# Hybrid block of softmax attention and gated linear attention

A Trainium2 kernel in raw Bass, and a series of changes to it. Each change is traced through the code, then its result is given.

The kernel works on 4096 rows as 32 blocks of 128, in two phases, each with its own `nc.Block` and its own SBUF buffers. The first phase splits the input weights into high and low fp16 parts, then runs `steps`, a software pipeline in which the engines project block t while they finish attention and gated linear attention for block t - 1; the split activations go out to `hts` and `ots`. The second phase loads these back and runs `stepsb`, which forms gates, merges the two branches, applies the output projection, adds the residual and normalises. All five engines trace the same step function shape: a few steps with integer t, a `Fori` loop over pairs of steps, and a tail. Order between and within engines comes from semaphores whose counts are computed from t, while `proj`, `vbuf`, `xin` and `hT` alternate by parity.

## The inputs

The reference program's inputs, by name, type and shape:

~~~text
x: float32 [1, 4096, 1024]
positions: int32 [1, 4096]
g_in: float32 [1, 1024]
w_in: float32 [1, 1024, 4880]
w_alpha_up: float32 [1, 16, 256]
b_alpha: float32 [1, 256]
attn_sinks: float32 [1, 8]
g_gla_norm: float32 [1, 512]
w_out_a: float32 [1, 512, 1024]
w_out_b: float32 [1, 512, 1024]
w_o: float32 [1, 1024, 1024]
g_final: float32 [1024]
~~~

## The kernel

This version passes the check below. Parts that the changes do not touch are left out, as marked.

~~~python
from contextlib import ExitStack
import numpy as np
import concourse.bass as bass
from concourse import mybir
ALU = mybir.AluOpType
ACT = mybir.ActivationFunctionType
AX = mybir.AxisListType
F32 = mybir.dt.float32
F16 = mybir.dt.float16
I32 = mybir.dt.int32
U32 = mybir.dt.uint32
RMAX = bass.bass_isa.ReduceOp.max
P = 128
D = 1024
KT = D // P
SEQ = 4096
NBLK = SEQ // P
HEADS, KVH, HD = 8, 2, 64
GRP = HEADS // KVH
HALF = HD // 8
THETA = 500000.0
BH, BK, BV = 4, 64, 128
RANK = 16
CH = 64
EPS = 1e-6
NEG = -1e30
BIG_ARG = 40.0
MAGIC = 12582912.0
ROPE_OPS = 18
QC, KC, VC, ZAC = 0, 512, 640, 768
QBC, KBC, VBC, ZBC, ALC = 1280, 1536, 1792, 2304, 2816
NA = ALC + RANK
CHUNKS = [(c, min(c + 512, NA)) for c in range(0, NA, 512)]
NCH = len(CHUNKS)
GATE0 = NCH
OUTA, OUTB = GATE0 + 4, GATE0 + 5
WO0 = GATE0 + 6
NW = WO0 + 2
def two_pi_parts():
# ... lines 40 to 46 left out
    return parts + [float(np.float32(rest))]
def need(eng, sem, n):
    if isinstance(n, int) and n <= 0:
        return
    eng.wait_ge(sem, n)
def hybrid_block(nc, x, positions, g_in, w_in, w_alpha_up, b_alpha, attn_sinks, g_gla_norm,
                 w_out_a, w_out_b, w_o, g_final, out):
    with ExitStack() as ctx:
        def sb(name, shape, dt=F32, stack=ctx):
            return stack.enter_context(nc.sbuf_tensor(name, shape, dt))
        def sem(name):
            return ctx.enter_context(nc.semaphore(name))
        bank = [ctx.enter_context(nc.psum_tensor(f"bank{i}", [P, 512], F32)) for i in range(8)]
        hts = nc.dram_tensor("hts", [NBLK, P, 2 * KT * P], F16, kind="Internal").ap()
        ots = nc.dram_tensor("ots", [NBLK, P, 2 * KT * P], F16, kind="Internal").ap()
# ... lines 62 to 88 left out
        def gla_gain(n):
            return [ggla[:, k:k + 1] for k in range(BH)] if n == OUTB else None
        def prep_gains(n):
            if n < OUTA:
                return [gin[:, k:k + 1] for k in range(KT)]
            return gla_gain(n)
# ... lines 95 to 107 left out
        def shaped(tile, n):
            k, w = chunk_source(n).shape[1:]
            return tile[:, 0:k * w].rearrange("p (k n) -> p k n", k=k)
        class Prep:
            def __init__(self, lo, hi, stage, dest):
                self.lo, self.hi, self.stage, self.dest = lo, hi, stage, dest
                self.gained = [n for n in range(NW) if prep_gains(n)]
            def load(self, sp, n):
                need(sp, s_wlo, n - 1)
                sp.dma_start(shaped(self.stage[n % 2], n), chunk_source(n)).then_inc(s_raw[n % 2], 16)
            def raw_here(self, eng, n):
                eng.wait_ge(s_raw[n % 2], 16 * (n // 2 + 1))
            def gain(self, act, n):
                gains = prep_gains(n)
# ... lines 122 to 136 left out
            def over_partitions(self, pool, n):
                pool.wait_ge(s_wmax, n + 1)
                pool.partition_all_reduce(wall[:, n:n + 1], wmax[:, n:n + 1], P, RMAX).then_inc(s_wall, 1)
            def scales(self, dve, n):
                c = slice(n, n + 1)
                dve.wait_ge(s_wall, n + 1)
                dve.tensor_scalar(wpow[:, c], wall[:, c], 1e-30, None, ALU.max).then_inc(s_wsm, 1)
                dve.wait_ge(s_wsm, 4 * n + 1)
                dve.tensor_scalar(wpow[:, c].bitcast(U32), wpow[:, c].bitcast(U32), 0x7F800000, None,
                                  ALU.bitwise_and).then_inc(s_wsm, 1)
                dve.wait_ge(s_wsm, 4 * n + 2)
                dve.tensor_scalar(wscale[:, c], wpow[:, c], 2.0 ** -10, None, ALU.mult).then_inc(s_wsm, 1)
                dve.wait_ge(s_wsm, 4 * n + 3)
                dve.reciprocal(winv[:, c], wscale[:, c]).then_inc(s_wsm, 1)
            def split_hi(self, act, n):
                act.wait_ge(s_wsm, 4 * n + 4)
                if not prep_gains(n):
                    self.raw_here(act, n)
                hi, _ = self.dest(n)
                act.activation(hi, shaped(self.stage[n % 2], n), ACT.Copy,
                               scale=winv[:, n:n + 1]).then_inc(s_whi, 1)
            def split_lo(self, dve, n):
                dve.wait_ge(s_whi, n + 1)
                hi, lo = self.dest(n)
                dve.scalar_tensor_tensor(lo, shaped(self.stage[n % 2], n), winv[:, n:n + 1], hi,
                                         ALU.mult, ALU.subtract).then_inc(s_wlo, 1)
            def on_sync(self, sp):
                for n in range(self.lo, self.hi):
                    self.load(sp, n)
            def on_scalar(self, act):
                for n in range(self.lo, self.hi + 1):
                    if n < self.hi:
                        self.gain(act, n)
                    if n > self.lo:
                        self.split_hi(act, n - 1)
# ... lines 172 to 179 left out
            def on_gpsimd(self, pool):
                for n in range(self.lo, self.hi):
                    self.over_partitions(pool, n)
        def rsqrt_start(dve, s_ss, n, s_v, total, v, width):
            need(dve, s_ss, n)
            dve.tensor_scalar(v, total, 1.0 / width, EPS, ALU.mult, ALU.add).then_inc(s_v, 1)
        def rsqrt_table(act, s_v, n, s_t, k, v, ln, y):
            need(act, s_v, n)
            act.activation(ln, v, ACT.Ln).then_inc(s_t, 1)
            need(act, s_t, k + 1)
            act.activation(y, ln, ACT.Exp, scale=-0.5).then_inc(s_t, 1)
# ... lines 191 to 199 left out
        with ExitStack() as actx:
            def sa(name, shape, dt=F32):
                return sb(name, shape, dt, actx)
# ... lines 203 to 272 left out
            oinv = sa("oinv", [P, 2])
            opow = sa("opow", [P, 2])
            tick = sa("tick", [P, 2])
            ang = brn[:, 0:256]
            pos_i = arena[:, 1, 1024:1024 + NBLK].bitcast(I32)
            pos_f = arena[:, 1, 1056:1056 + NBLK]
            s_x = [sem("x_even"), sem("x_odd")]
            s_xss = sem("x_square_sum")
# ... lines 281 to 289 left out
            s_evD = sem("evac_by_vector")
            s_vb = sem("v_kept")
            s_rm = sem("rope_products")
            s_rp = sem("roped")
# ... lines 294 to 331 left out
            s_slt = sem("silu_tables")
            s_sll = sem("silu_softplus")
            s_sle = sem("silu_sigmoid")
            s_sl = sem("silu")
            s_br = sem("branches_normed")
            s_gat = sem("branches_gated")
            s_om = sem("out_maxima")
            s_o16 = sem("out_split")
            s_otr = sem("out_transposed")
            s_oT = sem("oT_copied")
            s_ost = sem("oT_stored")
            s_rope = sem("rotary_angles")
            s_trig = sem("rotary_tables")
            s_zero = sem("cleared")
            def dest_a(n):
                a, b = CHUNKS[n]
                return wh[:, :, a:b], wl[:, :, a:b]
            prep = Prep(0, NCH, [arena[:, 0, :], arena[:, 1, :]], dest_a)
            def steps(eng, step):
                for t in range(4):
                    step(t, t // 2, t % 2)
                with eng.Fori(0, (NBLK - 6) // 2) as i:
                    for u in range(2):
                        step(i * 2 + (4 + u), i + 2, u)
                for t in range(NBLK - 2, NBLK + 2):
                    step(t, t // 2, t % 2)
            def known(t):
                return isinstance(t, int)
            def has_front(t):
                return not known(t) or t < NBLK
            def has_xprep(t):
                return not known(t) or t + 1 < NBLK
            def has_back(t):
                return not known(t) or 1 <= t <= NBLK
            def has_turn(t):
                return not known(t) or 2 <= t <= NBLK + 1
            block = actx.enter_context(nc.Block())
            @block.sync
            def _(sp):
                def load_x(n, h, u):
                    need(sp, s_x16, (n - 1) * 2)
                    sp.dma_start(xin[u][:, :], x[bass.ds(n * P, P), :]).then_inc(s_x[u], 16)
# ... lines 374 to 381 left out
                prep.load(sp, 0)
                sp.wait_ge(s_trig, 2)
                for n in range(1, NCH):
                    prep.load(sp, n)
                def step(t, h, u):
                    if not known(t) or t + 2 < NBLK:
                        load_x(t + 2, h + 1, u)
                    if has_xprep(t):
                        need(sp, s_hT, (t + 2) * 2)
                        sp.dma_start(hts[bass.ds(t + 1, 1)].rearrange("a p n -> (a p) n"),
                                     hT[1 - u][:, :, :, :].rearrange("p a k t -> p (a k t)")
                                     ).then_inc(s_hst[1 - u], 16)
                    if has_turn(t):
                        need(sp, s_oT, (t - 1) * 2)
                        sp.dma_start(ots[bass.ds(t - 2, 1)].rearrange("a p n -> (a p) n"),
                                     oT[:, :, :, :].rearrange("p a k t -> p (a k t)")
                                     ).then_inc(s_ost, 16)
                sp.wait_ge(s_hT, 2)
                sp.dma_start(hts[0], hT[0][:, :, :, :].rearrange("p a k t -> p (a k t)")).then_inc(s_hst[0], 16)
                steps(sp, step)
                for s, n in ((s_hst[0], NBLK // 2), (s_hst[1], NBLK // 2), (s_ost, NBLK)):
                    sp.wait_ge(s, 16 * n)
            @block.gpsimd
            def _(pool):
# ... lines 406 to 415 left out
                    pool.affine_select(out=m[:, :], in_=m[:, :], compare_op=op, fill=0.0, base=0,
                                       pattern=[[-sign, P]], channel_multiplier=sign).then_inc(s_msk, 1)
                pool.memset(q1[:, :, :, :], 0.0).then_inc(s_zero, 1)
                pool.memset(q5[:, :, :, :], 0.0).then_inc(s_zero, 1)
                pool.memset(state[:, :, :, :], 0.0).then_inc(s_zero, 1)
                pool.memset(att[:, :, :], 0.0).then_inc(s_zero, 1)
                pool.memset(carry[:, :, :], 0.0).then_inc(s_zero, 1)
                pool.memset(seg[:, :, :], 1.0).then_inc(s_zero, 1)
                pool.wait_ge(s_zero, 6)
                pool.memset(seg[:, :, 0:1], 0.0).then_inc(s_zero, 1)
                prep.on_gpsimd(pool)
                def step(t, h, u):
                    if not has_back(t):
                        return
                    b, pr = t - 1, proj[1 - u]
                    pool.wait_ge(s_evA, t * 3)
                    pool.wait_ge(s_evD, t * 3)
                    need(pool, s_pvo, b)
                    pool.wait_ge(s_trig, 2)
                    qk = pr[:, 0:VC].rearrange("p (h d) -> p h d", d=HD)
                    x1, x2 = qk[:, :, 0:HALF], qk[:, :, HALF:2 * HALF]
                    c = cosT[:, bass.ds(b, 1), :].broadcast_to([P, HEADS + KVH, HALF])
                    s = sinT[:, bass.ds(b, 1), :].broadcast_to([P, HEADS + KVH, HALF])
                    for n, (a, f) in enumerate(((x1, c), (x2, s), (x2, c), (x1, s))):
                        pool.tensor_tensor(rt[:, n], a, f, ALU.mult).then_inc(s_rm, 1)
                    pool.tensor_copy(vbuf[1 - u][:, :], pr[:, VC:VC + P]).then_inc(s_vb, 1)
                    need(pool, s_rm, t * 4)
                    pool.tensor_tensor(x1, rt[:, 0], rt[:, 1], ALU.subtract).then_inc(s_rp, 1)
                    pool.tensor_tensor(x2, rt[:, 2], rt[:, 3], ALU.add).then_inc(s_rp, 1)
                    need(pool, s_sle, t)
                    pool.tensor_tensor(sil[:, 0:512], sil[:, 0:512], pr[:, ZAC:ZAC + 512], ALU.mult).then_inc(s_sl, 1)
                    pool.tensor_tensor(sil[:, 512:], sil[:, 512:], pr[:, ZBC:ZBC + 512], ALU.mult).then_inc(s_sl, 1)
                steps(pool, step)
            @block.scalar
            def _(act):
                def x_squares(n, h, u):
                    need(act, s_x[u], 16 * h + 16)
                    act.activation(junk[:, :], xin[u][:, :], ACT.Square, accum_out=ss[:, :]).then_inc(s_xss, 1)
                def x_table(n):
                    rsqrt_table(act, s_xv, n + 1, s_xt, n * 2, var[:, :], lnv[:, :], y0[:, :])
                def x_evac(n, h, u):
                    need(act, s_xtr, n + 1)
                    need(act, s_pj, (n - 1) * NCH)
                    need(act, s_hst[u], 16 * h)
                    for a in range(2):
                        act.activation(hT[u][:, a].rearrange("p k t -> p (k t)"),
                                       bank[2 + a][:, :].bitcast(F16), ACT.Copy).then_inc(s_hT, 1)
# ... lines 463 to 476 left out
                act.wait_ge(s_rope, 2 + 2 * ROPE_OPS + 3)
                act.activation(sinT[:, :, :].rearrange("p n i -> p (n i)"), ang, ACT.Sin).then_inc(s_trig, 1)
                act.activation(cosT[:, :, :].rearrange("p n i -> p (n i)"), brn[:, 256:512],
                               ACT.Sin).then_inc(s_trig, 1)
                x_squares(0, 0, 0)
                x_table(0)
# ... lines 483 to 485 left out
                def step(t, h, u):
                    b, pr = t - 1, proj[1 - u]
                    back = has_back(t)
                    if has_xprep(t):
# ... lines 490 to 493 left out
                    if back:
# ... lines 495 to 516 left out
                        act.activation(es[:, :], dsk[:, :], ACT.Exp).then_inc(s_es, 1)
                        for hd in range(HEADS):
                            act.activation(scs[:, hd, :], scs[:, hd, :], ACT.Exp, bias=nm[:, hd:hd + 1],
                                           scale=HD ** -0.5, accum_out=rsum[:, hd:hd + 1]).then_inc(s_ex, 1)
                        need(act, s_dif, b * 4 + 4)
                        need(act, s_gq, b * 8)
# ... lines 523 to 532 left out
                        need(act, s_ost, (t - 2) * 16)
                        for a in range(2):
                            act.activation(oT[:, a].rearrange("p k t -> p (k t)"),
                                           bank[2 + a][:, :].bitcast(F16), ACT.Copy).then_inc(s_oT, 1)
                    if has_front(t):
                        evac(t, u, 4)
                    if back:
                        need(act, s_kt, t)
                        act.activation(k2[:, :, :].rearrange("p a t -> p (a t)"), bank[4][:, 0:256],
                                       ACT.Copy).then_inc(s_k2, 1)
                    if has_xprep(t):
                        x_evac(t + 1, h + u, 1 - u)
                    if back:
                        need(act, s_go, t)
                        act.activation(og[:, :, :].rearrange("p h v -> p (h v)"), bank[5][:, :],
                                       ACT.Copy).then_inc(s_og, 1)
                        need(act, s_og, t)
                        for hd in range(BH):
                            act.activation(junk[:, hd * BV:(hd + 1) * BV], og[:, hd, :], ACT.Square,
                                           accum_out=ss4[:, hd:hd + 1]).then_inc(s_gss, 1)
                        rsqrt_table(act, s_gv, t, s_gt, b * 2, var4[:, :], ln4[:, :], y4[:, :])
                steps(act, step)
            @block.tensor
            def _(pe):
                def turn16(tile, s_in, n_in):
                    need(pe, s_in, n_in)
                    for a in range(2):
                        dst = bank[2 + a][:, :].bitcast(F16)
                        for k in range(KT):
                            last = pe.transpose(dst[:, k * P:(k + 1) * P], tile[:, a, k * P:(k + 1) * P],
                                                ident16[:, :])
                    return last
                def chunk(t, u, c):
                    a, b = CHUNKS[c]
                    if c == 0:
                        need(pe, s_hT, (t + 1) * 2)
                    if known(t) and t == 0:
# ... lines 570 to 581 left out
                    last.then_inc(s_pj, 1)
                def qk_turn(t, b, pr):
                    need(pe, s_rp, t * 2)
                    need(pe, s_k2, b)
                    for j in range(GRP):
                        last = pe.transpose(bank[4][:, j * P:(j + 1) * P], pr[:, j * P:(j + 1) * P], ident[:, :])
                    last.then_inc(s_t1, 1)
                    need(pe, s_og, b)
                    pe.transpose(bank[5][:, 0:P], pr[:, KC:KC + P], ident[:, :])
                    pe.transpose(bank[5][0:RANK, P:2 * P], pr[:, ALC:NA], ident[:, :]).then_inc(s_t1, 1)
                    need(pe, s_st, b * 4)
                    for j in range(4):
                        last = pe.transpose(bank[6][:, j * P:(j + 1) * P], pr[:, QBC + j * P:QBC + (j + 1) * P],
                                            ident[:, :])
                    last.then_inc(s_t1, 1)
# ... lines 597 to 644 left out
                def values(t, b, u):
# ... lines 646 to 661 left out
                    last.then_inc(s_kt, 1)
                def gla_out(t, b, pr):
                    need(pe, s_am, t)
                    need(pe, s_st, b * 4)
# ... lines 666 to 681 left out
                turn16(x16, s_x16, 2).then_inc(s_xtr, 1)
                def step(t, h, u):
                    b, pr = t - 1, proj[1 - u]
                    front, back = has_front(t), has_back(t)
                    if front:
                        chunk(t, u, 0)
                    if back:
                        if known(t) and b == 0:
                            pe.wait_ge(s_const, 16 * 6)
                            pe.wait_ge(s_zero, 7)
                        qk_turn(t, b, pr)
                    if front:
                        chunk(t, u, 1)
                    if back:
                        logits(t, b)
                        if known(t) and b == 0:
                            scores0(t)
                        else:
                            scores(t, b, u)
                    if front:
                        chunk(t, u, 2)
                    if has_turn(t):
                        need(pe, s_zs, min(t, NBLK) * 2 if known(t) else t * 2)
                        need(pe, s_oT, (t - 2) * 2)
                        turn16(o16, s_o16, (t - 1) * 4).then_inc(s_otr, 1)
                    if front:
                        chunk(t, u, 3)
                    if back:
                        probs_turn(t, b)
                        gla_scores(t, b)
                    if front:
                        chunk(t, u, 4)
                    if back:
                        values(t, b, u)
                    if has_xprep(t):
                        if has_turn(t):
                            need(pe, s_oT, (t - 1) * 2)
                        elif back:
                            need(pe, s_zs, t * 2)
                        else:
                            need(pe, s_hT, 2)
                        turn16(x16, s_x16, (t + 2) * 2).then_inc(s_xtr, 1)
                    if front:
                        chunk(t, u, 5)
                    if back:
                        gla_out(t, b, pr)
                steps(pe, step)
            @block.vector
            def _(dve):
                count = [0]
                def link(ins):
                    ins.then_inc(s_rope, 1)
                    count[0] += 1
                    dve.wait_ge(s_rope, count[0])
# ... lines 736 to 740 left out
                for i in range(HALF):
                    ins = dve.tensor_scalar(a3[:, :, i], pos_f, float(inv_freq[i]), None, ALU.mult)
                link(ins)
                turn = [brn[:, 256 * i:256 * (i + 1)] for i in range(1, 4)]
# ... lines 745 to 747 left out
                for _ in range(2):
                    link(dve.tensor_scalar(n0, ang, float(1 / (2 * np.pi)), None, ALU.mult))
                    link(dve.tensor_scalar(n2, n0, 2.0 ** -22, MAGIC, ALU.mult, ALU.add))
                    link(dve.tensor_scalar(n2, n2, MAGIC, None, ALU.subtract))
                    link(dve.scalar_tensor_tensor(n0, n2, -2.0 ** 22, n0, ALU.mult, ALU.add))
                    link(dve.tensor_scalar(n1, n0, 2.0 ** -11, MAGIC, ALU.mult, ALU.add))
                    link(dve.tensor_scalar(n1, n1, MAGIC, None, ALU.subtract))
                    link(dve.scalar_tensor_tensor(n0, n1, -2.0 ** 11, n0, ALU.mult, ALU.add))
                    link(dve.tensor_scalar(n0, n0, MAGIC, None, ALU.add))
                    link(dve.tensor_scalar(n0, n0, MAGIC, None, ALU.subtract))
                    for c in (c1, c2, c3):
                        for n, w in ((n2, 2.0 ** 22), (n1, 2.0 ** 11), (n0, 1.0)):
# ... lines 760 to 765 left out
                def x_start(n):
                    rsqrt_start(dve, s_xss, n + 1, s_xv, ss[:, :], var[:, :], D)
                def x_split(n, u):
                    rsqrt_newton(dve, s_xt, n * 2, s_xn, n * 4, var[:, :], y0[:, :], nt[:, 0:1], rstd[:, :])
                    need(dve, s_xn, n * 4 + 4)
                    need(dve, s_xtr, n)
                    dve.tensor_scalar(x16[:, 0], xin[u][:, :], rstd[:, 0:1], None, ALU.mult).then_inc(s_x16, 1)
                    need(dve, s_x16, n * 2 + 1)
                    dve.scalar_tensor_tensor(x16[:, 1], xin[u][:, :], rstd[:, 0:1], x16[:, 0], ALU.mult,
                                             ALU.subtract).then_inc(s_x16, 1)
                def evac(t, u, c):
                    a, b = CHUNKS[c]
                    dve.wait_ge(s_pj, t * NCH + (c + 1))
                    if c == 1:
                        need(dve, s_inc, t - 1)
                        need(dve, s_gat, t - 1)
                    dve.tensor_scalar(proj[u][:, a:b], bank[1][:, 0:b - a], wscale[:, c:c + 1], None,
                                      ALU.mult).then_inc(s_evD, 1)
                dve.memset(tick[:, :], 0.0)
                x_start(0)
                x_split(0, 0)
                prep.on_vector(dve)
                def wait_carrier():
                    dve.tensor_copy(tick[:, 0:1], tick[:, 1:2])
                def softmax_shift(t, b, first):
                    for g in range(KVH):
                        hs = slice(g * GRP, (g + 1) * GRP)
                        if first:
                            dve.memset(scs[:, hs, :], NEG).then_inc(s_pv0, 1)
                        need(dve, s_pv0, t * 2 - 1 + g)
                        need(dve, s_sc, b * 4 + 1 + 2 * g)
                        wait_carrier()
                        dve.copy_predicated(scs[:, hs, :],
                                            tri[:, :].bitcast(U32).unsqueeze(1).broadcast_to([P, GRP, P]),
                                            bank[(4, 6)[g]][:, :].rearrange("p (h k) -> p h k", h=GRP)
                                            ).then_inc(s_sel, 1)
                        need(dve, s_sel, b * 2 + 1 + g)
                        dve.tensor_reduce(mx[:, hs], scs[:, hs, :], AX.X, ALU.max).then_inc(s_mx, 1)
                    need(dve, s_mx, t * 2)
                    dve.scalar_tensor_tensor(mm[:, :], mx[:, :], HD ** -0.5, sinks[:, :], ALU.mult,
                                             ALU.max).then_inc(s_sm, 1)
                    need(dve, s_sm, b * 3 + 1)
                    dve.tensor_scalar(nm[:, :], mm[:, :], -1.0, None, ALU.mult).then_inc(s_sm, 1)
                    dve.tensor_tensor(dsk[:, :], sinks[:, :], mm[:, :], ALU.subtract).then_inc(s_sm, 1)
                def gate_sums(t, b):
                    need(dve, s_spt, b * 2 + 2)
                    dve.scalar_tensor_tensor(gsp, sp_, -1.0, zs, ALU.mult, ALU.min).then_inc(s_sp, 1)
                    need(dve, s_sp, t)
                    dve.tensor_tensor_scan(cum[:, :, :, :].rearrange("p a b c -> p (a b c)"),
                                           seg[:, :, :].rearrange("p a c -> p (a c)"), gsp, 0.0,
# ... lines 816 to 860 left out
                def step(t, h, u):
                    b, pr = t - 1, proj[1 - u]
                    front, back = has_front(t), has_back(t)
                    first = known(t) and b == 0
                    if has_xprep(t):
                        x_start(t + 1)
                    if back:
# ... lines 868 to 880 left out
                        for n, c in enumerate((ZAC, ZBC)):
                            dve.scalar_tensor_tensor(sil[:, n * 512:(n + 1) * 512], pr[:, c:c + 512], -1.0,
                                                     sil[:, n * 512:(n + 1) * 512], ALU.mult,
                                                     ALU.max).then_inc(s_sll, 1)
# ... lines 885 to 888 left out
                    if back:
                        need(dve, s_z, t)
                        for p in range(2):
                            dve.tensor_scalar(zs[:, p * P:(p + 1) * P], bank[2][:, p * P:(p + 1) * P],
                                              bal[:, p:p + 1], None, ALU.add).then_inc(s_zs, 1)
                        need(dve, s_zs, t * 2)
                        dve.tensor_scalar(sp_, zs, -1.0, BIG_ARG, ALU.mult, ALU.min).then_inc(s_spm, 1)
# ... lines 896 to 901 left out
                        need(dve, s_den, b * 2 + 1)
                        dve.reciprocal(rden[:, :], den[:, :]).then_inc(s_den, 1)
                        probs_mask(t, b)
                        need(dve, s_at, t)
# ... lines 906 to 920 left out
                    if back:
                        need(dve, s_inc, t)
                        for p in range(2):
                            for hh in range(2):
                                r = slice(hh * BK, (hh + 1) * BK)
                                dve.scalar_tensor_tensor(
                                    state[r, p, hh, :], state[r, p, hh, :],
                                    e3[r, p * P + P - 1:p * P + P],
                                    bank[6][r, p * 256 + hh * BV:p * 256 + (hh + 1) * BV],
                                    ALU.mult, ALU.add).then_inc(s_st, 1)
                        rsqrt_start(dve, s_gss, t * 4, s_gv, ss4[:, :], var4[:, :], BV)
                        rsqrt_newton(dve, s_gt, b * 2, s_gn, b * 4, var4[:, :], y4[:, :], nt4[:, :], r4[:, :])
                        need(dve, s_gn, t * 4)
                        dve.tensor_tensor(brn[:, 512:].rearrange("p (h d) -> p h d", h=BH), og[:, :, :],
                                          r4[:, :].unsqueeze(2).broadcast_to([P, BH, BV]),
                                          ALU.mult).then_inc(s_br, 1)
                        need(dve, s_br, t * 2)
                        need(dve, s_sl, t * 2)
                        dve.tensor_tensor(brn, brn, sil, ALU.mult).then_inc(s_gat, 1)
                        need(dve, s_gat, t)
                        b2 = brn.rearrange("p (a n) -> p a n", a=2)
                        osc = oscale[:, bass.ds(b, 1), :].rearrange("p a b -> p (a b)")
                        dve.tensor_reduce(omax[:, :], b2, AX.X, ALU.max, apply_absolute_value=True
                                          ).then_inc(s_om, 1)
                        need(dve, s_om, b * 5 + 1)
                        dve.tensor_scalar(omax[:, :], omax[:, :], 1e-30, None, ALU.max).then_inc(s_om, 1)
                        need(dve, s_om, b * 5 + 2)
                        dve.tensor_scalar(omax[:, :].bitcast(U32), omax[:, :].bitcast(U32), 0x7F800000, None,
                                          ALU.bitwise_and).then_inc(s_om, 1)
                        need(dve, s_om, b * 5 + 3)
                        dve.tensor_scalar(opow[:, :], omax[:, :], 2.0 ** -10, None, ALU.mult).then_inc(s_om, 1)
                        need(dve, s_om, b * 5 + 4)
                        dve.tensor_copy(osc, opow[:, :])
                        dve.reciprocal(oinv[:, :], opow[:, :]).then_inc(s_om, 1)
                        need(dve, s_om, t * 5)
                        need(dve, s_otr, b)
                        for a in range(2):
                            dve.tensor_scalar(o16[:, 0, a * 512:(a + 1) * 512], b2[:, a], oinv[:, a:a + 1],
                                              None, ALU.mult).then_inc(s_o16, 1)
                        need(dve, s_o16, b * 4 + 2)
                        for a in range(2):
                            dve.scalar_tensor_tensor(o16[:, 1, a * 512:(a + 1) * 512], b2[:, a],
                                                     oinv[:, a:a + 1], o16[:, 0, a * 512:(a + 1) * 512],
                                                     ALU.mult, ALU.subtract).then_inc(s_o16, 1)
                steps(dve, step)
        with ExitStack() as bctx:
            def sc_(name, shape, dt=F32):
                return sb(name, shape, dt, bctx)
            gh = sc_("gh", [P, 2, KT, 2 * D], F16)
            wa = sc_("wa", [P, 2, 2, BH, D], F16)
            wo = sc_("wo", [P, 2, KT, D], F16)
            barena = sc_("barena", [P, 2, 4096])
# ... lines 973 to 1009 left out
            s_w = sem("out_products")
            s_r = sem("residual_added")
            s_fss = sem("final_square_sum")
            s_fv = sem("final_var")
            s_ft = sem("final_rsqrt_table")
            s_fn = sem("final_rsqrt_newton")
            s_fin = sem("finished")
            s_out = [sem("stored_even"), sem("stored_odd")]
            def dest_b(n):
                if n < OUTA:
                    a = (n - GATE0) * 512
                    return gh[:, 0, :, a:a + 512], gh[:, 1, :, a:a + 512]
                if n < WO0:
                    return wa[:, n - OUTA, 0], wa[:, n - OUTA, 1]
                a = (n - WO0) * 512
                return wo[:, 0, :, a:a + 512], wo[:, 1, :, a:a + 512]
            prepb = Prep(GATE0, NW, [barena[:, 0, :], barena[:, 1, :]], dest_b)
            def stepsb(eng, step):
                for t in range(3):
                    step(t, t // 2, t % 2)
                with eng.Fori(0, (NBLK - 4) // 2) as i:
                    step(i * 2 + 3, i + 1, 1)
                    step(i * 2 + 4, i + 2, 0)
                step(NBLK - 1, NBLK // 2 - 1, 1)
                step(NBLK, NBLK // 2, 0)
            def frontb(t):
                return not isinstance(t, int) or t < NBLK
            def tailb(t):
                return not isinstance(t, int) or t >= 1
            block = bctx.enter_context(nc.Block())
            @block.sync
            def _(sp):
                prepb.on_sync(sp)
                sp.wait_ge(s_wlo, NW)
                sp.dma_start(gfin, g_final.partition_broadcast(P)).then_inc(s_gf, 16)
                def load(t, h, u):
                    need(sp, s_y, (t - 1) * 4)
                    sp.dma_start(hb[u][:, :, :, :].rearrange("p a k t -> p (a k t)"),
                                 hts[bass.ds(t, 1)].rearrange("a p n -> (a p) n")).then_inc(s_hb[u], 16)
                    sp.dma_start(ob[u][:, :, :, :].rearrange("p a k t -> p (a k t)"),
                                 ots[bass.ds(t, 1)].rearrange("a p n -> (a p) n")).then_inc(s_ob[u], 16)
                    need(sp, s_r, (t - 1) * 2)
                    sp.dma_start(xb[u][:, :], x[bass.ds(t * P, P), :]).then_inc(s_xb[u], 16)
                load(0, 0, 0)
                def step(t, h, u):
                    if not isinstance(t, int) or t + 1 < NBLK:
                        load(t + 1, h + u, 1 - u)
                    if tailb(t):
                        need(sp, s_fin, t)
                        sp.dma_start(out[bass.ds((t - 1) * P, P), :], fin[1 - u]).then_inc(s_out[1 - u], 16)
                stepsb(sp, step)
                for s in s_out:
                    sp.wait_ge(s, 16 * (NBLK // 2))
            @block.gpsimd
            def _(pool):
                prepb.on_gpsimd(pool)
                def step(t, h, u):
                    if frontb(t):
                        for j in range(2):
                            need(pool, s_yt, t * 4 + 2 * j + 2)
                            need(pool, s_m16, t * 2)
                            pool.tensor_tensor(mg[:, j * 512:(j + 1) * 512], ta, tb, ALU.add).then_inc(s_mg, 1)
                stepsb(pool, step)
            @block.scalar
            def _(act):
                prepb.on_scalar(act)
                def sigmoids(t, j):
# ... lines 1077 to 1082 left out
                    for a in range(2):
                        need(act, s_gl, t * 4 + 2 * j + a + 1)
                        act.activation(sg[j][a], sg[j][a], ACT.Exp, scale=-1.0).then_inc(s_sg, 1)
                def step(t, h, u):
                    if frontb(t):
                        sigmoids(t, 0)
                    if tailb(t):
                        need(act, s_mt, t)
                        need(act, s_w, (t - 1) * 2)
                        for a in range(2):
                            act.activation(mT[:, a].rearrange("p k t -> p (k t)"),
                                           bank[4 + a][:, :].bitcast(F16), ACT.Copy).then_inc(s_mT, 1)
                    if frontb(t):
                        sigmoids(t, 1)
                    if tailb(t):
                        need(act, s_r, t * 2)
                        act.activation(junkb[:, :], res, ACT.Square, accum_out=ss[:, :]).then_inc(s_fss, 1)
                        rsqrt_table(act, s_fv, t, s_ft, (t - 1) * 2, var[:, :], lnv[:, :], y0[:, :])
                stepsb(act, step)
            @block.tensor
            def _(pe):
# ... lines 1104 to 1133 left out
                def final(t, j):
# ... lines 1135 to 1141 left out
                    last.then_inc(s_w, 1)
                def step(t, h, u):
                    if frontb(t):
                        need(pe, s_hb[u], 16 * h + 16)
                        gate(t, u, 0, 0)
                        gate(t, u, 0, 1)
                    if tailb(t):
                        merged_turn(t)
                    if frontb(t):
                        need(pe, s_ob[u], 16 * h + 16)
                        branch(t, u, 0, 0)
                        branch(t, u, 0, 1)
                    if tailb(t):
                        final(t, 0)
                        final(t, 1)
                    if frontb(t):
                        for a in range(2):
                            gate(t, u, 1, a)
                        for a in range(2):
                            branch(t, u, 1, a)
                stepsb(pe, step)
            @block.vector
            def _(dve):
# ... lines 1165 to 1184 left out
                def merge(t, j):
                    for a, o in ((0, ta), (1, tb)):
# ... lines 1187 to 1190 left out
                        dve.scalar_tensor_tensor(o, bank[2 + a][:, :], ysc[:, a:a + 1], sg[j][a], ALU.mult,
                                                 ALU.mult).then_inc(s_yt, 1)
                def step(t, h, u):
                    front, tail = frontb(t), tailb(t)
                    if front:
                        softplus_gates(t, 0)
                        dve.tensor_tensor(ysc[:, :], oscale[:, bass.ds(t, 1), :].rearrange("p a b -> p (a b)"),
                                          wscale[:, OUTA:OUTB + 1], ALU.mult).then_inc(s_ys, 1)
                        need(dve, s_ys, t + 1)
                        merge(t, 0)
                    if tail:
                        dve.tensor_scalar(rsc[:, :], wscale[:, WO0:WO0 + 2], msc[:, 0:1], None,
                                          ALU.mult).then_inc(s_rs, 1)
                        need(dve, s_rs, t)
                        need(dve, s_xb[1 - u], 16 * (h + u))
                        need(dve, s_fn, (t - 1) * 4)
                        need(dve, s_fin, t - 1)
                        for j in range(2):
                            need(dve, s_w, (t - 1) * 2 + j + 1)
                            dve.scalar_tensor_tensor(res[:, j * 512:(j + 1) * 512], bank[6 + j][:, :],
                                                     rsc[:, j:j + 1], xb[1 - u][:, j * 512:(j + 1) * 512],
                                                     ALU.mult, ALU.add).then_inc(s_r, 1)
                    if front:
                        softplus_gates(t, 1)
                        merge(t, 1)
                        need(dve, s_mg, t * 2 + 2)
                        dve.tensor_reduce(mmax[:, :], mg, AX.X, ALU.max, apply_absolute_value=True
                                          ).then_inc(s_ms, 1)
                        need(dve, s_ms, t * 5 + 1)
                        dve.tensor_scalar(mmax[:, :], mmax[:, :], 1e-30, None, ALU.max).then_inc(s_ms, 1)
                        need(dve, s_ms, t * 5 + 2)
                        dve.tensor_scalar(mmax[:, :].bitcast(U32), mmax[:, :].bitcast(U32), 0x7F800000, None,
                                          ALU.bitwise_and).then_inc(s_ms, 1)
                        need(dve, s_ms, t * 5 + 3)
                        dve.tensor_scalar(msc[:, :], mmax[:, :], 2.0 ** -10, None, ALU.mult).then_inc(s_ms, 1)
                        need(dve, s_ms, t * 5 + 4)
                        dve.reciprocal(minv[:, :], msc[:, :]).then_inc(s_ms, 1)
                        need(dve, s_ms, t * 5 + 5)
                        need(dve, s_mt, t)
                        dve.tensor_scalar(m16[:, 0], mg, minv[:, 0:1], None, ALU.mult).then_inc(s_m16, 1)
                        need(dve, s_m16, t * 2 + 1)
                        dve.scalar_tensor_tensor(m16[:, 1], mg, minv[:, 0:1], m16[:, 0], ALU.mult,
                                                 ALU.subtract).then_inc(s_m16, 1)
                    if tail:
                        rsqrt_start(dve, s_fss, t, s_fv, ss[:, :], var[:, :], D)
                        rsqrt_newton(dve, s_ft, (t - 1) * 2, s_fn, (t - 1) * 4, var[:, :], y0[:, :],
                                     nt[:, 0:1], rstd[:, :])
                        need(dve, s_fn, t * 4)
                        need(dve, s_out[1 - u], 16 * (h - 1 + u))
                        dve.scalar_tensor_tensor(fin[1 - u], res, rstd[:, 0:1], gfin, ALU.mult,
                                                 ALU.mult).then_inc(s_fin, 1)
                stepsb(dve, step)
_INS = ["x", "positions", "g_in", "w_in", "w_alpha_up", "b_alpha", "attn_sinks", "g_gla_norm",
        "w_out_a", "w_out_b", "w_o", "g_final"]
def kernel(**inputs):
# ... lines 1246 to 1251 left out
    for name in _INS:
# ... lines 1253 to 1257 left out
        args.append(nc.dram_tensor(f"in_{name}_dram", a.shape, _mybir.dt.from_np(a.dtype),
                                   kind="ExternalInput").ap())
    out = nc.dram_tensor("out_0_dram", (SEQ, D), _mybir.dt.float32, kind="ExternalOutput").ap()
# ... lines 1261 to 1264 left out
~~~

## The check

Each version is built for the chip and then run in the instruction-level simulator with its race detector on. The run must end, and the outputs must be finite and agree with the reference within bounds. A version can fail by a data race (a PSUM bank conflict among them), a semaphore race, a deadlock, NaN or inf, wrong values, a read of memory that it has not written, or a refusal by the build. The simulator fills memory that was never written with NaN and refuses most reads of bytes that still belong to an earlier tile.

## Change 1, to the kernel above

~~~diff
--- before.py
+++ after.py
@@ -347,12 +347,12 @@
                 a, b = CHUNKS[n]
                 return wh[:, :, a:b], wl[:, :, a:b]
             prep = Prep(0, NCH, [arena[:, 0, :], arena[:, 1, :]], dest_a)
-            def steps(eng, step):
-                for t in range(4):
-                    step(t, t // 2, t % 2)
-                with eng.Fori(0, (NBLK - 6) // 2) as i:
+            def steps(eng, step, lead=0):
+                step(0, 0, 0)
+                step(1, 0, 1)
+                with eng.Fori(0, (NBLK - 4) // 2) as i:
                     for u in range(2):
-                        step(i * 2 + (4 + u), i + 2, u)
+                        step(i * 2 + (2 + u), i + 1, u)
                 for t in range(NBLK - 2, NBLK + 2):
                     step(t, t // 2, t % 2)
             def known(t):
@@ -794,7 +794,6 @@
                             dve.memset(scs[:, hs, :], NEG).then_inc(s_pv0, 1)
                         need(dve, s_pv0, t * 2 - 1 + g)
                         need(dve, s_sc, b * 4 + 1 + 2 * g)
-                        wait_carrier()
                         dve.copy_predicated(scs[:, hs, :],
                                             tri[:, :].bitcast(U32).unsqueeze(1).broadcast_to([P, GRP, P]),
                                             bank[(4, 6)[g]][:, :].rearrange("p (h k) -> p h k", h=GRP)
@@ -1025,11 +1024,10 @@
                 return wo[:, 0, :, a:a + 512], wo[:, 1, :, a:a + 512]
             prepb = Prep(GATE0, NW, [barena[:, 0, :], barena[:, 1, :]], dest_b)
             def stepsb(eng, step):
-                for t in range(3):
-                    step(t, t // 2, t % 2)
-                with eng.Fori(0, (NBLK - 4) // 2) as i:
-                    step(i * 2 + 3, i + 1, 1)
-                    step(i * 2 + 4, i + 2, 0)
+                step(0, 0, 0)
+                with eng.Fori(0, (NBLK - 2) // 2) as i:
+                    step(i * 2 + 1, i, 1)
+                    step(i * 2 + 2, i + 1, 0)
                 step(NBLK - 1, NBLK // 2 - 1, 1)
                 step(NBLK, NBLK // 2, 0)
             def frontb(t):
~~~

The change unrolls fewer leading iterations in `steps` and `stepsb`, so their loops start at t = 2 and t = 1, gives `steps` an unused `lead` parameter, and drops `wait_carrier()` before `copy_predicated`. Two things are to be checked: whether every `need` count and branch is right for the iterations now run symbolically, and whether `copy_predicated` stays ordered behind `s_pv0` and `s_sc` without the `tick` copy.

The loop in `steps` makes (32 - 4) // 2 = 14 trips over t = 2 to 29, with `h` = i + 1 = t // 2; t = 0, 1 and 30 to 33 stay integers. A symbolic t makes every `has_` test true. That fits: `has_turn` begins at 2, and at t = 29 `load_x(t + 2, h + 1, u)` loads block 31. The case `b == 0` is t = 1, outside the loop. `need` skips integers only, so `need(pe, s_oT, (t - 2) * 2)` waits for 0 at t = 2, which is met at once. `stepsb` makes 15 trips over t = 1 to 30, inside both `frontb` and `tailb`, and `16 * (h - 1 + u)` starts at 0, never below. The branches and counts printed here hold.

`need(dve, s_pv0, t * 2 - 1 + g)` and `need(dve, s_sc, b * 4 + 1 + 2 * g)` now stand directly before `copy_predicated`. At t = 1 the two memsets of `scs` raise `s_pv0` to 1 and 2, the counts awaited for g = 0 and 1. The dropped copy touched `tick` alone, not `scs`, `tri` or a bank. VectorE passes its waits in program order, so `copy_predicated` still follows both.

Verdict: it passes the check.

Result: the version passed the check.

## Change 2, on top of change 1

~~~diff
--- before.py
+++ after.py
@@ -794,6 +794,7 @@
                             dve.memset(scs[:, hs, :], NEG).then_inc(s_pv0, 1)
                         need(dve, s_pv0, t * 2 - 1 + g)
                         need(dve, s_sc, b * 4 + 1 + 2 * g)
+                        wait_carrier()
                         dve.copy_predicated(scs[:, hs, :],
                                             tri[:, :].bitcast(U32).unsqueeze(1).broadcast_to([P, GRP, P]),
                                             bank[(4, 6)[g]][:, :].rearrange("p (h k) -> p h k", h=GRP)
@@ -947,10 +948,9 @@
                         dve.tensor_scalar(omax[:, :].bitcast(U32), omax[:, :].bitcast(U32), 0x7F800000, None,
                                           ALU.bitwise_and).then_inc(s_om, 1)
                         need(dve, s_om, b * 5 + 3)
-                        dve.tensor_scalar(opow[:, :], omax[:, :], 2.0 ** -10, None, ALU.mult).then_inc(s_om, 1)
+                        dve.tensor_scalar(osc, omax[:, :], 2.0 ** -10, None, ALU.mult).then_inc(s_om, 1)
                         need(dve, s_om, b * 5 + 4)
-                        dve.tensor_copy(osc, opow[:, :])
-                        dve.reciprocal(oinv[:, :], opow[:, :]).then_inc(s_om, 1)
+                        dve.reciprocal(oinv[:, :], osc).then_inc(s_om, 1)
                         need(dve, s_om, t * 5)
                         need(dve, s_otr, b)
                         for a in range(2):
~~~

The change writes the output scale straight into `osc`, takes the reciprocal from there instead of going through `opow` and a `tensor_copy`, and restores `wait_carrier()` before `copy_predicated`. Two things are to be checked: whether the `s_om` increments and waits still order the write of `osc` before `dve.reciprocal` reads it, and whether `oscale` holds each block's scale when the second phase forms `ysc`.

Per block `s_om` rises five times: at the `tensor_reduce`, the `ALU.max`, the `bitwise_and`, the multiply by `2.0 ** -10` and the reciprocal. The removed `tensor_copy` raised nothing, so the counts stay. The multiply writes `osc` and brings the count to `b * 5 + 4`; `need(dve, s_om, b * 5 + 4)` stands between it and `dve.reciprocal(oinv[:, :], osc)`. The reciprocal thus reads a completed write, and `need(dve, s_om, t * 5)` covers `oinv`.

`osc` is `oscale[:, bass.ds(b, 1), :]` flattened, and t = 1 to 32 gives b = 0 to 31, one slot per block, holding the value that `opow` used to pass on. The second phase forms `ysc` on VectorE as well, and VectorE has by then waited for every multiply, the last at 31 * 5 + 4 = 159. Each slot holds its block's scale.

`wait_carrier()` reads `tick[:, 1:2]`, filled by `dve.memset(tick[:, :], 0.0)` ahead of the `s_x16` wait in `x_split(0, 0)`. Between two carriers of `softmax_shift` stands `need(dve, s_sel, b * 2 + 1 + g)`, a wait on a later VectorE instruction, so their repeated writes of `tick[:, 0:1]` are ordered.

Verdict: it passes the check.

Result: the version passed the check.

## Change 3, on top of change 1

~~~diff
--- before.py
+++ after.py
@@ -548,7 +548,7 @@
                                        ACT.Copy).then_inc(s_og, 1)
                         need(act, s_og, t)
                         for hd in range(BH):
-                            act.activation(junk[:, hd * BV:(hd + 1) * BV], og[:, hd, :], ACT.Square,
+                            act.activation(junk[:, 0:BV], og[:, hd, :], ACT.Square,
                                            accum_out=ss4[:, hd:hd + 1]).then_inc(s_gss, 1)
                         rsqrt_table(act, s_gv, t, s_gt, b * 2, var4[:, :], ln4[:, :], y4[:, :])
                 steps(act, step)
@@ -794,6 +794,7 @@
                             dve.memset(scs[:, hs, :], NEG).then_inc(s_pv0, 1)
                         need(dve, s_pv0, t * 2 - 1 + g)
                         need(dve, s_sc, b * 4 + 1 + 2 * g)
+                        wait_carrier()
                         dve.copy_predicated(scs[:, hs, :],
                                             tri[:, :].bitcast(U32).unsqueeze(1).broadcast_to([P, GRP, P]),
                                             bank[(4, 6)[g]][:, :].rearrange("p (h k) -> p h k", h=GRP)
~~~

The change makes the four per-head `ACT.Square` activations write their elementwise results to the same columns, `junk[:, 0:BV]`, and restores `wait_carrier()` before `copy_predicated`. Two things are to be checked: whether each `ss4` column still receives its own head's sum before `s_gss` lets `rsqrt_start` read it, and whether the repeated writes to `junk[:, 0:BV]` are ordered among themselves and against every other access of `junk`.

Each activation reads its own `og[:, hd, :]` after `need(act, s_og, t)` and sends its sum to its own column, `accum_out=ss4[:, hd:hd + 1]`. Each raises `s_gss` by 1. `rsqrt_start(dve, s_gss, t * 4, ...)` waits for 4 at t = 1, so VectorE reads `ss4` after all four sums. That place holds.

In the version it starts from, head `hd` wrote columns 128 * hd to 128 * hd + 127 of `junk`, four disjoint ranges. Now heads 0 and 1 both write columns 0 to 127. The loop body is a single activation with no wait, and `s_gss` is awaited by VectorE, not by ScalarE between heads. ScalarE's next wait is `need(act, s_gv, n)` in `rsqrt_table`, behind all four. At t = 1 head 1's write of `junk` therefore starts with no semaphore showing that head 0's has completed, and the race detector rejects it.

A chip would not be harmed: the Trainium skill's page "PSUM — Partial Sum Buffer" calls ScalarE's queue strict FIFO, and what goes on to the norm is `ss4`, not the overwritten squares.

Verdict: it fails with a data race.

Result: the version failed with a data race.

~~~text
RaceCondition: Single-core race (core 0)
WRITE(junk) without proper synchronization with prior op WRITE(junk) which is Activation instruction #104, but this WRITE is only synchronized with Activation instructions through #103.
Prior Instruction I-479 : ACT Activation wait:S[gla_out_copied]>=1 out=[dt.float16@junk_set:[[1024, 128], [1, 128]], dt.float32@ss4_set:[[4, 128], [1, 1]]] in=[dt.float32@og_set:[[512, 128], [1, 128]], 0, 1, 0] func=ActivationFunctionType.Square  update:S[gla_square_sum]++1
Current Instruction I-480 : ACT Activation out=[dt.float16@junk_set:[[1024, 128], [1, 128]], dt.float32@ss4_set+1:[[4, 128], [1, 1]]] in=[dt.float32@og_set+128:[[512, 128], [1, 128]], 0, 1, 0] func=ActivationFunctionType.Square  update:S[gla_square_sum]++1
~~~
